# A change to a kernel

A Trainium2 kernel in Tile. Each change is traced through the code before it is run; then its result is given, and at the end why.

## The inputs

From the reference program:

~~~python
D_MODEL = 1024
BATCH = 1
SEQ = 1024
DEPTH = 1
MIX_WIDTH = D_MODEL
HG_WIDTH = MIX_WIDTH // 2
HG_HEAD_DIM = 128
HG_HEADS = HG_WIDTH // HG_HEAD_DIM
GL_WIDTH = MIX_WIDTH - HG_WIDTH
GL_HEADS = 4
GL_DV = GL_WIDTH // GL_HEADS
GL_DK = GL_DV // 2
GL_QK = GL_HEADS * GL_DK
GATE_RANK = 16
GATE_TAU = 16.0
CHUNK = 16
N_GROUPS = 8
EXPERTS_PER_GROUP = 8
N_EXPERTS = N_GROUPS * EXPERTS_PER_GROUP
TOP_K = 2
D_EXPERT = D_MODEL // 2
MOE_BLOCK = 128
DEEPNORM_ALPHA = (2.0 * DEPTH) ** 0.25
DEEPNORM_BETA = (8.0 * DEPTH) ** -0.25
LN_EPS = 1e-5
IN_SPLITS = (HG_WIDTH, HG_WIDTH, HG_WIDTH, HG_WIDTH, GL_QK, GL_QK, GL_WIDTH, GATE_RANK, GL_WIDTH)
IN_COLS = sum(IN_SPLITS)
kernel_name = 'hymba_hgrn2_gla_hmoe_deepnorm'
_drawn_inputs = setup_inputs
def setup_inputs(seed: int = 0) -> dict:
    key = jax.random.key(seed)
    ks = jax.random.split(key, 20)
    L = DEPTH
    f32 = jnp.float32
    def nrm(k, shape, scale):
        return jax.random.normal(k, shape, f32) * scale
    col_scale = jnp.concatenate([jnp.full((n,), DEEPNORM_BETA if i in (2, 6) else 1.0, f32)
                                 for i, n in enumerate(IN_SPLITS)])
    return {
        'x': nrm(ks[0], (BATCH, SEQ, D_MODEL), 1.0),
        'w_in': nrm(ks[1], (L, D_MODEL, IN_COLS), D_MODEL ** -0.5) * col_scale,
        'w_a2': nrm(ks[2], (L, GATE_RANK, GL_QK), GATE_RANK ** -0.5),
        'b_a': nrm(ks[3], (L, GL_QK), 0.1),
        'lb_logits': nrm(ks[4], (L + 1, HG_WIDTH), 0.5),
        'norm_h': 1.0 + nrm(ks[5], (L, HG_WIDTH), 0.02),
        'norm_g': 1.0 + nrm(ks[6], (L, GL_WIDTH), 0.02),
        'w_out': nrm(ks[7], (L, MIX_WIDTH, D_MODEL), MIX_WIDTH ** -0.5 * DEEPNORM_BETA),
        'ln1_g': 1.0 + nrm(ks[8], (L, D_MODEL), 0.02),
        'ln1_b': nrm(ks[9], (L, D_MODEL), 0.02),
        'w_group_router': nrm(ks[10], (L, D_MODEL, N_GROUPS), D_MODEL ** -0.5),
        'w_expert_router': nrm(ks[11], (L, D_MODEL, N_EXPERTS), D_MODEL ** -0.5),
        'w_gate': nrm(ks[12], (L, N_EXPERTS, D_MODEL, D_EXPERT), D_MODEL ** -0.5 * DEEPNORM_BETA),
        'w_up': nrm(ks[13], (L, N_EXPERTS, D_MODEL, D_EXPERT), D_MODEL ** -0.5 * DEEPNORM_BETA),
        'w_down': nrm(ks[14], (L, N_EXPERTS, D_EXPERT, D_MODEL), D_EXPERT ** -0.5 * DEEPNORM_BETA),
        'ln2_g': 1.0 + nrm(ks[15], (L, D_MODEL), 0.02),
        'ln2_b': nrm(ks[16], (L, D_MODEL), 0.02),
    }
def setup_inputs(seed=0):
    import zlib
    import numpy as np
    out = dict(_drawn_inputs(seed))
    spreads = {}
    factors = {'w_a2': 2.684,
     'b_a': 6.441,
     'norm_h': 8.0,
     'norm_g': 8.0,
     'ln1_g': 2.947,
     'ln1_b': 2.803,
     'ln2_g': 2.863,
     'ln2_b': 2.858}
    for name, (base, spread) in spreads.items():
        noise = np.random.default_rng([zlib.crc32(name.encode()), seed]).standard_normal(out[name].shape)
        drawn = base * np.exp(spread * noise) if base else spread * noise
        out[name] = __import__('jax').numpy.asarray(drawn.astype(out[name].dtype))
    for name, factor in factors.items():
        out[name] = (out[name] * factor).astype(out[name].dtype)
    return out
~~~

## The kernel

This version passes the check below. Parts that the changes do not touch are left out, as marked.

~~~python
from contextlib import ExitStack
from types import SimpleNamespace
import numpy as np
import concourse.bass as bass
import concourse.tile as tile
from concourse import mybir
from concourse._compat import with_exitstack
F32 = mybir.dt.float32
F32R = mybir.dt.float32r
BF = mybir.dt.bfloat16
I32 = mybir.dt.int32
AF = mybir.ActivationFunctionType
# ... lines 13 to 16 left out
D = 1024
NT = T // 128
KT = D // 128
# ... lines 20 to 23 left out
GP = 4
NG = NE // (2 * GP)
# ... lines 26 to 42 left out
    c[:, C_SL128:C_SL128 + 128] = p[None, :]
    c[:, C_TOK:C_TOK + 8] = 128 * np.arange(8)[None, :] + p[:, None] + 1
    c[:, C_TOKN:C_TOKN + 8] = c[:, C_TOK:C_TOK + 8] - BIG
    c[:, C_I8:C_I8 + 8] = np.arange(8)[None, :]
    c[:, C_BLK:C_BLK + NOV] = np.arange(NOV)[None, :]
    return c
@with_exitstack
def mixer_moe_kernel(ctx: ExitStack, tc: tile.TileContext, x_in, xT_in, wf_in, wv_in, wvg_in, wa2_in,
                     cols_in, wout_in, ln_in, wr_in, wg_in, wu_in, wd_in, const_in, out):
    nc = tc.nc
    npair = NE // 2
    V, S, G, PE = nc.vector, nc.scalar, nc.gpsimd, nc.tensor
    cpool = ctx.enter_context(tc.tile_pool(name="consts", bufs=1))
    voap = ctx.enter_context(tc.tile_pool(name="voa", bufs=1))
    dram = ctx.enter_context(tc.tile_pool(name="dram", bufs=1, space=bass.MemoryType.DRAM))
    cst = cpool.tile([128, C_MSK], F32, name="cst")
    cols = cpool.tile([128, 66], F32, name="cols")
    ident = cst[:, C_ID:C_ID + 128]
    VO = [voap.tile([128, NT, 4, 128], F32, name="VO0"), None]
    def vo(ts, h):
# ... lines 63 to 68 stand in the diff
        pad = dict(padded_shape=[128, 2 * NT])
        ve = pool.tile([128, n], F32, name=nm + "ve", **pad)
        V.tensor_scalar(ve, var, EPS, None, op0=OP.add)
        y = pool.tile([128, n], F32, name=nm + "y", **pad)
        t = pool.tile([128, n], F32, name=nm + "t", **pad)
        V.tensor_scalar(t.bitcast(I32), ve.bitcast(I32), 1, None, op0=OP.logical_shift_right)
        V.tensor_scalar(y.bitcast(I32), t.bitcast(I32), -1.0, float(0x5F3759DF), op0=OP.mult, op1=OP.add)
        for _ in range(3):
            V.tensor_tensor(t, y, y, OP.mult)
            V.scalar_tensor_tensor(t, t, -0.5, ve, op0=OP.mult, op1=OP.mult)
            V.scalar_tensor_tensor(y, t, 1.5, y, op0=OP.add, op1=OP.mult)
        return y
    def after(a, b, reason, kind=mybir.DependencyClass.Sync):
        tc.add_manual_dep(a.ins, b.ins.name, mybir.DependencyInfo(kind, mybir.DependencyReason.DATA), reason=reason)
    def order(a, b, reason):
        after(a, b, reason, mybir.DependencyClass.NoSync)
    xpool = tc.alloc_tile_pool(name="xT", bufs=1, side="right")
    xh = xpool.tile([128, KT, T], F32R, name="xh")
    xl = xpool.tile([128, KT, T], F32R, name="xl")
# ... lines 88 to 114 left out
    queue, wts, heads = [], {}, []
    done, count, cur, limit = [0], [0], [None], [0]
    def weights(i, parts=2):
        if queue[i][0] is None:
# ... lines 119 to 124 left out
        def part(j):
            ks = slice(j * m, j * m + m)
            raw = wst.tile([128, m, 128], F32, name="wr", bufs=2)
            nc.sync.dma_start(raw, queue[i][0][:, ks])
# ... lines 129 to 131 left out
    def block(i):
        hi, lo = wts.pop(i)
        pieces = queue[i + 1][2](i + 1) if i + 1 < len(queue) else []
        made = 0
        for n in range(2):
            ps = ps_proj.tile([128, 512], F32, name="pp")[:hi.shape[-1]]
            ts = slice(n * 512, (n + 1) * 512)
            for k in range(KT):
                terms = [(hi, xh), (hi, xl)] + ([(lo, xh)] if lo is not None else [])
                for j, (w, x_) in enumerate(terms):
# ... lines 142 to 146 left out
                    if k == KT - 1 and j == len(terms) - 1:
                        queue[i][1](ps, ts)
                    yield
        for _, piece in pieces:
            piece()
    free, whole = set(), []
    def homes_of(g, j):
        if g < 2:
            if j == 0:
                whole[:] = [voap.tile([128, KT, 512], F32R, name="VO1")]
# ... lines 157 to 161 left out
    def v_weights(i):
        g, src = queue[i][3], queue[i][0]
# ... lines 164 to 176 left out
    def v_block(i):
        w = wts.pop(i)
        g = queue[i][3]
        if g == 2:
            VO[1] = voap.tile([128, NT, 4, 128], F32, name="VO1")
        pieces = queue[i + 1][2](i + 1)
        made = 0
        for b in range(NT // 2):
            ps = ps_proj.tile([128, 2, 256], F32, name="pp")
            for half in range(2):
                for t in range(2):
                    ts = slice((2 * b + t) * 128, (2 * b + t + 1) * 128)
                    for k in range(4 * half, 4 * half + 4):
# ... lines 190 to 201 left out
        for _, p_ in pieces:
            p_()
    def step():
        if cur[0] is None:
            if done[0] == limit[0]:
                return False
            cur[0] = (v_block if queue[done[0]][3] is not None else block)(done[0])
        try:
            next(cur[0])
# ... lines 211 to 216 left out
    def fill(n):
        end = count[0] + n
        while count[0] < end and step():
            pass
    def need(i):
        while done[0] <= i and step():
            pass
# ... lines 224 to 248 left out
    def put(name, src, evac):
        at[name] = len(queue)
        queue.append((src, evac, weights, None))
# ... lines 252 to 255 left out
    def put_v(g):
        at[f"v{g}"] = len(queue)
        queue.append(((wv_in[g] if g < 3 else wvg_in)[:, :, 0:256], None, v_weights, g))
# ... lines 259 to 274 left out
    def first_blocks():
# ... lines 276 to 284 left out
        def load_w(E, w, i):
            E.dma_start(raw[w][:, ks(i)], queue[w][0][:, ks(i)])
# ... lines 287 to 307 left out
        nc.sync.dma_start(cols, cols_in)
        nc.sync.dma_start(cst, const_in[:, :C_MSK])
        for i in range(2):
# ... lines 311 to 316 left out
            if i == 0:
                order(c, early_x, "x goes first")
        for i in range(2):
            for q in range(4):
                order(lower(q, i, 2), up, "the upper parts go first")
# ... lines 322 to 324 left out
        banks = [[ps_proj.tile([128, 512], F32, name="pp") for _ in range(2)] for _ in range(2)]
        def products(n, w, k, own, cs=slice(0, 512)):
# ... lines 327 to 331 left out
            else:
                PE.matmul(banks[n][w], hi[:, k], xl[:, k, ts], start=False, stop=(k == KT - 1))
                if k == KT - 1:
                    out_ = queue[w][1](banks[n][w], ts)
                    if n == w == 0:
                        order(out_, cast, "x goes first")
        for c0, c1 in ((0, 128), (128, 256), (256, 512)):
            for k in range(KT)[ks(0)]:
                products(0, 0, k, True, slice(c0, c1))
        for own in (True, False):
            for i in range(2):
                for w in range(own and i == 0, 2):
                    for k in range(KT)[ks(i)]:
                        products(0, w, k, own)
        for w in range(2):
            for own in (True, False):
                for k in range(KT):
                    products(1, w, k, own)
        done[0] = 2
        for _, piece in v_weights(2):
            piece()
    def setup():
        ac = g1.tile([128, 512], F32, name="acc")
        mskf, gar = ac[:, 0:160], ac[:, 256:384].rearrange("p (k n) -> p k n", n=16)
# ... lines 356 to 361 stand in the diff
        V.tensor_tensor(sm, cols[:, 0:4], cols[:, 4:8], OP.max)
        V.tensor_tensor(e0, cols[:, 0:4], sm, OP.subtract)
        V.tensor_tensor(e1, cols[:, 4:8], sm, OP.subtract)
        S.activation(e0, e0, AF.Exp)
        S.activation(e1, e1, AF.Exp)
        V.tensor_tensor(e1, e0, e1, OP.add)
        V.reciprocal(e1, e1)
        V.tensor_tensor(lb, e0, e1, OP.mult)
        V.tensor_scalar(oml, lb, -1.0, 1.0, op0=OP.mult, op1=OP.add)
        V.tensor_copy(mski, mskf)
        V.tensor_copy(msk0, mskf[:, 0:32])
        for t_ in Ab:
            G.memset(t_, 0.0)
        G.memset(ones, 1.0)
        S.copy(gahl[:, :, 0:16], gar)
        V.tensor_tensor(gahl[:, :, 16:32], gar, gahl[:, :, 0:16], OP.subtract)
    ready = {}
    carried = []
    def prepare(u):
        k, q = kq[u]
        lg = g1.tile([128, T], F32, name="lg")
        P = g1.tile([128, T], F32, name="P")
        ready[u] = q, k, lg, P
        if u < 4:
            V.tensor_scalar(k, k, oml[:, u:u + 1], lb[:, u:u + 1], op0=OP.mult, op1=OP.add)
            S.activation(lg, k, AF.Ln)
            yield
            V.tensor_scalar(k, k, -1.0, 1.0, op0=OP.mult, op1=OP.add)
        else:
            p = u - 4
            ba = cols[:, 8 + p:9 + p]
            e = g2.tile([128, T], F32, name="d")
            for n in range(4):
                ts = slice(n * 256, (n + 1) * 256)
                zp_ = bank()[:, 0:256]
                r = slice(32 * n, 32 * n + 32)
                PE.matmul(zp_, wa2[r, p * 128:(p + 1) * 128], gaT[r], start=True, stop=True)
                S.activation(e[:, ts], zp_, AF.Abs, bias=ba)
                V.tensor_scalar(lg[:, ts], zp_, ba, 0.0, op0=OP.add, op1=OP.min)
                if n % 2:
                    yield
            S.activation(e, e, AF.Exp, scale=-1.0)
            S.activation(e, e, AF.Ln, bias=1.0)
            G.tensor_tensor(lg, lg, e, OP.subtract)
        yield
        for c in range(NT):
            cs = slice(c * 128, (c + 1) * 128)
            V.tensor_tensor_scan(P[:, cs], ones, lg[:, cs], 0.0, OP.mult, OP.add)
            if c % 2:
                yield
    def second(a, li):
        return a.rearrange("p c (n two h) -> p c n two h", two=2, h=1 << li)[:, :, :, 1] if li else a
    def gla(u):
# ... lines 415 to 422 left out
        def masked(sps, li):
            for hh in range(nh):
                if li == 0:
                    V.tensor_tensor(acc[:, hh], sps[hh], msk0[:, None, :].to_broadcast([128, NT, 32]), OP.mult)
                else:
                    m = second(mski[:, None, 32 * li:32 * li + 32], li)
                    V.copy_predicated(second(acc[:, hh], li), m.to_broadcast([128, NT, 16 >> li, 1 << li]),
# ... lines 430 to 433 left out
        def level(li):
# ... lines 435 to 449 left out
            else:
# ... lines 451 to 454 left out
                V.tensor_tensor(b4(e), b4(P), Pv[:, :, 0, h - 1:h].to_broadcast([128, nb, 2 * h]), OP.subtract)
# ... lines 456 to 460 left out
        def scores(li):
            Kt, Qt = kqs.pop(li)
            if li < 5:
# ... lines 464 to 471 left out
                if li == 4:
                    for hh in range(nh):
                        for j in range(4):
                            d_ = slice(32 * j, 32 * j + 32)
                            (G.tensor_copy if hh == 0 else S.copy)(A[hh][d_, :, d_], acc[d_, hh])
# ... lines 477 to 507 left out
        def decayed_q():
# ... lines 509 to 511 left out
            order(V.tensor_copy(gdec, QI.rearrange("p (c i) -> p c i", i=128)[:, :, 127]), made[6], "scores go first")
            order(V.tensor_tensor(QI, q, QI, OP.mult), made[6], "scores go first")
        def decayed_k():
            d = dd["k"] = g1.tile([128, T], F32, name="lg")
            dd["KLt"] = g1.tile([128, NT, 128], F32, name="KLt")
            V.tensor_tensor(d.rearrange("p (c i) -> p c i", i=128), Pc, Pc[:, :, 127:128].to_broadcast([128, NT, 128]),
                            OP.subtract)
            decay = S.activation(d, d, AF.Exp, scale=-sc)
            if h0 == 0:
                order(decay, heads[-1], "the next weights go first")
            order(V.tensor_tensor(d, k, d, OP.mult), made[4], "scores go first")
        def turn_k(half):
            tp = bank4()
            for i in range(4):
                c = half * 4 + i
                PE.transpose(tp[:, i], dd["k"][:, c * 128:(c + 1) * 128], ident)
            S.copy(dd["KLt"][:, half * 4:half * 4 + 4], tp)
        def states():
            ups = [bank4() for _ in range(2)]
# ... lines 531 to 541 left out
        def outputs(half):
            if not osb:
                osb.extend(g2.tile([128, NT, 128], F32, name="osb") for _ in range(nh))
                ssq.append(small.tile([128, 2, NT], F32, name="ssq")[:, :nh])
            ops = [bank4() for _ in range(nh)]
            for i in range(4):
                c = 4 * half + i
                for hh in range(nh):
                    if c:
                        PE.matmul(ops[hh][:, i], dd["QI"][rows[hh], c * 128:(c + 1) * 128], St[rows[hh], c - 1],
                                  start=(i == (half == 0)), stop=False)
            for i in range(4):
                c = 4 * half + i
                for hh in range(nh):
                    PE.matmul(ops[hh][:, i], A[hh][:, c], vo(c, h0 + hh), start=False, stop=(i == 3))
            for hh in range(nh):
                for i in range(4):
                    junk = small.tile([128, 128], BF, name="junk")
                    c = 4 * half + i
                    S.activation(junk, ops[hh][:, i], AF.Square, accum_out=ssq[0][:, hh, c:c + 1])
                V.tensor_copy(osb[hh][:, 4 * half:4 * half + 4], ops[hh])
        def norm():
# ... lines 564 to 566 left out
            for hh in range(nh):
                V.tensor_tensor(osb[hh], osb[hh], rs[:, hh, :, None].to_broadcast([128, NT, 128]), OP.mult)
        def turn_o(hh):
            gain = cols[:, 10 + h0 + hh:11 + h0 + hh]
            for half in range(2):
                tp = bank4()
                for i in range(4):
                    PE.transpose(tp[:, i], osb[hh][:, half * 4 + i], ident)
                V.tensor_scalar(vo(slice(half * 4, half * 4 + 4), h0 + hh), tp, gain, None, op0=OP.mult)
        return SimpleNamespace(level=level, scores=scores, decayed_q=decayed_q, decayed_k=decayed_k, turn_k=turn_k,
                               states=states, outputs=outputs, norm=norm, turn_o=turn_o, nh=nh, v=f"v{h0 // 2}")
    def mixer():
        limit[0] = at["g6"]
        for i in range(12):
            PE.matmul(zp, zt[:, 0:128], zt, start=True, stop=True)
        first_blocks()
        setup()
        for _ in prepare(0):
            pass
        old, un = None, gla(0)
        for li in range(3):
            un.level(li)
# ... lines 589 to 595 stand in the diff
            un.level(3)
            un.level(4)
            un.decayed_k()
            fill(18 if two else 26)
            un.scores(1)
            un.level(5)
            if two:
                fill(18)
            un.scores(2)
            un.level(6)
            un.decayed_q()
            free.add(u)
            fill(18 if two else 26)
            if old:
                old.turn_o(0)
            un.scores(3)
            if two:
                fill(18)
                if old.nh == 2:
                    old.turn_o(1)
                for half in range(2):
                    un.turn_k(half)
            un.scores(4)
            fill(18 if two else 26)
            if not two:
                for half in range(2):
                    un.turn_k(half)
            un.scores(5)
            un.scores(6)
# ... lines 625 to 652 stand in the diff
    tb = ctx.enter_context(tc.tile_pool(name="tables", bufs=1, reuse_waits="tile"))
    rank = tb.tile([128, NT, 2], F32, name="rank")
    gatev = tb.tile([128, NT, 2], F32, name="gatev")
    oh12 = tb.tile([128, 2, NT, NE], BF, name="oh12")
    oh1, oh2 = oh12[:, 0], oh12[:, 1]
    msum = tb.tile([128, NE], F32, name="msum")
    trib = tb.tile([128, 128], BF, name="trib")
    oneb = tb.tile([128, 128], BF, name="oneb")
    V.tensor_copy(trib, cst[:, C_TRI:C_TRI + 128])
    V.memset(oneb, 1.0)
    V.memset(msum, 0.0)
    first_slot = lambda n: cst[0:n, C_I8:C_I8 + 8, None].to_broadcast([n, 8, 8])
    V.tensor_copy(msum[0:1].rearrange("p (g e) -> p g e", g=8), first_slot(1))
    gidx = tb.tile([128, 2 * NG], I32, name="gidx")
    rtok = tb.tile([128, 2 * NG], F32, name="rtok")
    sidx = tb.tile([128, 2], I32, name="sidx")
    places = tb.tile([128, NE // 2], F32, name="places")
    place = tb.tile([128, 128], BF, name="place")
    by_place = cst[:, C_SL128:C_SL128 + 128].rearrange("p (k j h q) -> p h k q j", k=2, j=4, h=2)
# ... lines 672 to 678 left out
    def load_wout(k, raws, bufs=None):
        for c in range(0, D, 512):
# ... lines 681 to 685 left out
    W1N, W2N = 4, 4
    w2p = ctx.enter_context(tc.tile_pool(name="w2", bufs=W2N, reuse_waits="tile"))
    for k in range(0, KT, 2):
        wt = w2p.tile([128, 2, 2, D], F32R, name="w2u")
# ... lines 690 to 692 left out
    def split(t, half):
        ot = VO[half][:, t].rearrange("p h d -> p (h d)")
# ... lines 695 to 697 left out
        G.tensor_tensor(ol, ot, oh, OP.subtract)
        return oh, ol
    with tc.tile_pool(name="wor", bufs=4, reuse_waits="tile") as wor:
# ... lines 701 to 703 left out
    fill(1000)
    psA.close()
    wst.release()
    xpool.release()
    rp = b1.enter_context(tc.tile_pool(name="rp", bufs=2, reuse_waits="tile"))
    sp2 = b1.enter_context(tc.tile_pool(name="sp2", bufs=2, reuse_waits="tile"))
    wr = rp.tile([128, KT, 72], F32, name="wr", bufs=1)
    S.dma_start(wr, wr_in)
    w1p = ctx.enter_context(tc.tile_pool(name="w1", bufs=W1N, side="right", reuse_waits="tile"))
    preR = tc.alloc_tile_pool(name="preR", bufs=1, side="right", reuse_waits="tile")
    rows = preR.tile([128, 4, 2, 512], F32, name="w3u")
    rt = [rows[:, t] for t in range(4)]
    rt += [VO[0][:, 2 * t:2 * t + 2].rearrange("p a h d -> p a (h d)") for t in range(4)]
    units = []
    for e in range(0, NE, 2):
        units += [(w_, e + (b ^ (e // 2 % 2))) for w_ in (wg_in, wu_in, wd_in) for b in range(2)]
    NU = 6 * npair
    utile = {}
    def load_unit(i):
        if i >= NU:
# ... lines 724 to 735 stand in the diff
            pend.append((t, sv))
            return None
        cuts = (0, 1, 2, 3) if i == NU - 1 else (0, 4, 6, KT) if i == NU - 3 else (0, 2, 4) if src is wd_in else (0, 4, KT)
        both = pend[-1], (t, sv)
        for a_, b_ in zip(cuts, cuts[1:]):
            for t_, s_ in both:
                d = nc.sync.dma_start(t_[:, a_:b_], s_[:, a_:b_])
        for n in range(2) if i == NU - 1 else ():
            for t_, s_ in both:
                ns = slice(n * 512, (n + 1) * 512)
# ... lines 746 to 753 stand in the diff
    ps_h = psB.enter_context(tc.tile_pool(name="ps_h", bufs=4, space=PSUM))
    ps_xt = psB.enter_context(tc.tile_pool(name="ps_xt", bufs=2, space=PSUM))
    ps_l = psB.enter_context(tc.tile_pool(name="ps_l", bufs=1, space=PSUM))
    ps_t = psB.enter_context(tc.tile_pool(name="ps_t", bufs=1, space=PSUM))
    tabp = ps_t.tile([128, NE], F32, name="tabp")
    def router(t):
        lt = lgt.pop(t)
        el = lt[:, 8:72].rearrange("p (g e) -> p g e", g=8)
        tl = lambda n, w, d=F32: sp2.tile([128, w], d, name=n)
        gm, gi = tl("gm", 8), tl("gi", 8, mybir.dt.uint32)
        V.max(gm, lt[:, 0:8])
        V.max_index(gi, gm, lt[:, 0:8])
        og = tl("og", 8)
        V.tensor_tensor(og, cst[:, C_I8:C_I8 + 8], gi[:, 0:1].to_broadcast([128, 8]), OP.not_equal)
        sel = sp2.tile([128, 8, 8], F32, name="sel")
        V.scalar_tensor_tensor(sel, og[:, :, None].to_broadcast([128, 8, 8]), -3e38, el, op0=OP.mult, op1=OP.add)
        sl = sel.rearrange("p g e -> p (g e)")
        em, ei = tl("em", 8), tl("ei", 8, mybir.dt.uint32)
        V.max(em, sl)
        V.max_index(ei, em, sl)
        rtop[t] = V.tensor_tensor(oh12[:, :, t], expert[:, None, :].to_broadcast([128, 2, NE]),
                                  ei[:, 0:2, None].to_broadcast([128, 2, NE]), OP.is_equal)
# ... lines 776 to 779 left out
        count = lambda: V.tensor_tensor(msum, msum, m, OP.add)
        fin = tl("fin", 1)
        order(V.tensor_tensor(fin, ei[:, 1:2], ei[:, 0:1], OP.is_gt), mop, "the ranks' product goes first")
# ... lines 783 to 786 left out
        def gates(behind=None):
# ... lines 788 to 799 left out
            if behind:
                for o in ops:
                    order(o, behind, "the rows that are to be fetched go first")
# ... lines 803 to 806 left out
    def ranks(t, E=V):
# ... lines 808 to 813 left out
        wide = lambda a: a[:, :, None, None].to_broadcast([128, 2, 2, 32])
# ... lines 815 to 825 left out
        V.tensor_tensor(so, slots[:, None, :].to_broadcast([128, 2, CAP]),
                        rank[:, t, :, None].to_broadcast([128, 2, CAP]), OP.is_equal)
# ... lines 828 to 845 left out
    def w_out(t, half, ohl, behind=None):
        oh, ol = ohl
        hpt[t] = [ps_h.tile([128, 512], F32, name="hp") for _ in range(2)]
        for part, n in [(i, n) for i in range(2) for n in range(2)] if behind else [(None, 0), (None, 1)]:
            hp = hpt[t][n]
            ns = slice(n * 512, (n + 1) * 512)
            for i in range(4) if part is None else (2 * part, 2 * part + 1):
                k = 4 * half + i
# ... lines 854 to 857 left out
                if behind and i == 1 - n:
                    order(end, behind, "the router of the tile before goes first")
# ... lines 860 to 863 left out
    def norm1(t):
# ... lines 865 to 869 left out
        first = t % 2 == 0 and t < NT - 2
        if first:
            mvs[t + 1] = sp2.tile([128, 2, 2], F32, name="mv", bufs=2)
        mv2 = mvs[t + 1] if first else mvs.pop(t) if t < NT - 2 else sp2.tile([128, 1, 2], F32, name="mv1", bufs=2)
        V.bn_aggr(mv2[:, 0 if first else mv2.shape[1] - 1], st.rearrange("p a b -> p (a b)"))
        if first:
# ... lines 876 to 880 left out
        V.tensor_scalar(ve, var, EPS, None, op0=OP.add)
        V.tensor_scalar(g.bitcast(I32), ve.bitcast(I32), 1, None, op0=OP.logical_shift_right)
        V.tensor_scalar(hv, var, EPS, -0.5, op0=OP.add, op1=OP.mult)
        V.tensor_scalar(nrs.bitcast(I32), g.bitcast(I32), -1.0, float(0x5F3759DF - 2 ** 31), op0=OP.mult, op1=OP.add)
        for _ in range(3):
# ... lines 886 to 895 left out
    def scaled_rows(t):
        r = rt[t]
        rs, nm, _ = stats[t]
# ... lines 899 to 901 left out
    def logits(t):
        r = rt[t]
        tps = []
        for half in range(2):
            tp = ps_xt.tile([128, 4, 128], F32, name="xtp")
            for i in range(4):
                PE.transpose(tp[:, i], r[:, half, i * 128:(i + 1) * 128], ident)
            tps.append(tp)
        lp = (ps_h.tile([128, 512], F32, name="hp") if t > NT - 3 else ps_l.tile([128, 72], F32, name="lp"))[:, :72]
        for half in range(2):
            xt = rp.tile([128, 4, 128], F32, name="xt", bufs=2)
            S.copy(xt, tps[half])
            for i in range(4):
                c = half * 4 + i
                end = PE.matmul(lp, xt[:, i], wrg[:, c], start=(c == 0), stop=(c == KT - 1))
        rs, nm, _ = stats[t]
# ... lines 918 to 920 left out
        else:
            G.tensor_tensor(lg, csb[:, 0], nm.to_broadcast([128, 72]), OP.mult)
            G.tensor_tensor(lg, lg, csb[:, 1], OP.add)
        V.scalar_tensor_tensor(lg, lp, rs, lg, op0=OP.mult, op1=OP.add)
# ... lines 925 to 927 left out
    xa, xb = [rp.tile([128, 4, 128], F32, name="xt", bufs=2).rearrange("p a b -> p (a b)") for _ in range(2)]
    lnc = cols[:, 18:34].rearrange("p (a k) -> p a k", a=2)
    wrb = [x_[:, 0:288].rearrange("p (k n) -> p k n", n=72) for x_ in (xa, xb)]
    for i, w_ in enumerate(wrb):
        ks = slice(4 * i, 4 * i + 4)
        V.tensor_tensor(w_, wr[:, ks], lnc[:, 1, ks, None].to_broadcast([128, 4, 72]), OP.mult)
# ... lines 934 to 936 left out
    V.tensor_tensor(wrg, wr, lnc[:, 0, :, None].to_broadcast([128, KT, 72]), OP.mult)
# ... lines 938 to 954 left out
    for i in range(2):
        after(load_unit(i), ld, "the first rows of x go before weights that are needed later")
    for t in range(NT):
# ... lines 958 to 960 left out
        if t == 2:
            load_unit(2)
        if t == 4:
            load_unit(3)
# ... lines 965 to 973 left out
    for i in (6, 7):
        load_unit(i)
    stored = set()
    for t in range(NT):
        last = t == NT - 1
        second = split(t, 1)
        if last:
            load_unit(10)
# ... lines 982 to 999 left out
        if t == 4:
            load_unit(4)
    for i in (8, 9):
        load_unit(i)
# ... lines 1004 to 1006 left out
    rows_of = {(0, 0): xgs[0], (0, 1): xgs[1], (1, 0): xgs[2]}
    ln1, ln2 = [], []
    gates = router(t)
    for i, o in enumerate(ranks(t - 1, G)):
        order(o, newton[-6 + 2 * i], "between the steps of the last tile's norm")
        order(newton[-5 + 2 * i], o, "between the steps of the last tile's norm")
# ... lines 1013 to 1018 left out
    first = V.tensor_scalar(sidx, tokf[:, 0:2], -1.0, None, op0=OP.add)
    gates(first)
    so, rhs = rst[t]
    V.tensor_tensor(rhs[:, :, :, 1], oh12[:, :, t].rearrange("p j (a b) -> p j b a", b=2),
                    gatev[:, t, :, None, None].to_broadcast([128, 2, 2, 32]), OP.mult)
    gt = ps_l.tile([128, 72], F32, name="lp")[:, 0:32]
    table_part(1, gt)
    order(V.tensor_copy(gcol, tabp[:, 32:64]), first, "the rows that are to be fetched go first")
    tabs = V.tensor_tensor(gcol, gcol, gt, OP.add)
    own = tb.tile([128, NE // 2], F32, name="own")
    order(V.tensor_tensor(own, noff, tokf, OP.add), tabs, "the tables go first")
    fin = tb.tile([128, NE // 2], BF, name="fin")
    V.tensor_scalar(fin, own, BIG, None, op0=OP.is_lt)
    infront = tb.tile([128, NE // 2], BF, name="infront")
    quads = lambda a_: a_.rearrange("p (g q) -> p g q", q=GP)
# ... lines 1034 to 1036 left out
    V.tensor_copy(rtok.rearrange("p (g c) -> p g c", c=2)[:, :, 1], quads(own)[:, :, GP - 1])
    V.tensor_scalar(gidx.rearrange("p (g c) -> p g c", c=2)[:, :, 1], quads(own)[:, :, GP - 1], -1.0, None, op0=OP.add)
# ... lines 1039 to 1042 left out
    ps_c = mp.enter_context(tc.tile_pool(name="ps_c", bufs=4, space=PSUM))
    ps_x = mp.enter_context(tc.tile_pool(name="ps_x", bufs=2, space=PSUM))
    m1 = ctx.enter_context(tc.tile_pool(name="m1", bufs=1, reuse_waits="tile"))
    for xg in (xgs[2], xgs[0]):
        G.memset(xg, 0.0)
    mw = ctx.enter_context(tc.tile_pool(name="mw", bufs=2, reuse_waits="tile"))
    preL = tc.alloc_tile_pool(name="preL", bufs=1, reuse_waits="tile")
    def gather(dst, idx):
        return G.indirect_dma_start(out=dst, out_offset=None, in_=x1d,
                             in_offset=bass.IndirectOffsetOnAxis(ap=idx, axis=0),
                             bounds_check=T - 1, oob_is_err=False)
    def scatter(dst, idx, src, rows):
        return G.indirect_dma_start(out=dst, out_offset=bass.IndirectOffsetOnAxis(ap=idx, axis=0),
                             in_=src, in_offset=None, bounds_check=rows - 1, oob_is_err=False)
    def turned(products, halves, dst=None):
        xt = (xts if dst is None else dst).rearrange("p (c s) -> p c s", c=KT)
        for half in halves:
            tp = ps_x.tile([128, 4, 128], F32, name="tp")
            for i in range(4):
                products(tp[:, i], half * 4 + i)
            for i in range(4):
                c = half * 4 + i
                S.activation(xt[:, c], tp[:, i], AF.Identity, bias=cols[:, 42 + c:43 + c], scale=cols[:, 34 + c:35 + c])
        return xt
    def transposed(src, dst=None):
        sv = src.rearrange("p (k c) -> p c k", c=KT)
        return turned(lambda o, c: PE.transpose(o, sv[:, c], ident), (0, 1), dst)
# ... lines 1070 to 1079 left out
    def hidden(sg, ahead=()):
        hp = ps_x.tile([128, 4, 128], F32, name="tp")
        sv = sg.rearrange("p (k c) -> p c k", c=4)
        for c in range(4):
            PE.transpose(hp[:, c], sv[:, c], ident)
        hT = mw.tile([128, 4, 128], F32, name="hT", bufs=1)
        turn = ends["turn"] = V.tensor_copy(hT, hp)
        for o in ahead:
            order(o, turn, "the hidden rows go first")
        return hT
    def hidden_halves(sg):
        sv = sg.rearrange("p (k c) -> p c k", c=4)
        hT = mw.tile([128, 4, 128], F32, name="hT", bufs=1)
        for half, copy in enumerate((V.tensor_copy, S.copy)):
            cs = slice(2 * half, 2 * half + 2)
            hp = ps_x.tile([128, 2, 128], F32, name="tp")
            for i in range(2):
                PE.transpose(hp[:, i], sv[:, 2 * half + i], ident)
# ... lines 1098 to 1103 left out
    def norm2(o, stats_of, w, root=None):
# ... lines 1105 to 1118 left out
        for _ in range(1 if root else 3):
# ... lines 1120 to 1123 left out
        return V.scalar_tensor_tensor(o, o, rs, w[1], op0=OP.mult, op1=OP.add)
# ... lines 1125 to 1138 left out
    def gained(E, o):
        first = E.tensor_tensor(o, o, ln1[0], OP.mult)
        E.tensor_tensor(o, o, ln1[1], OP.add)
        return first
    def spread_in(col, w=None):
        n = col.shape[-1]
        w = mw.tile([128, n, 128], F32, name="sg", bufs=1) if w is None else w.rearrange("p (a b) -> p a b", a=n)
        V.tensor_tensor(w, ident[:, None, :].to_broadcast([128, n, 128]), col[:, :, None].to_broadcast([128, n, 128]),
                        OP.mult)
        return w
    def spread_out(w, name, pool):
        n = w.shape[1]
        tp = ps_x.tile([128, n, 128], F32, name="tp")
        PE.matmul(tp.rearrange("p a b -> p (a b)"), one1.to_broadcast([128, 128]), w.rearrange("p a b -> p (a b)"),
# ... lines 1153 to 1156 left out
    def slot_tokens(g):
        return spread_out(spread_in(tokf[:, GP * g:GP * g + GP]), "trow", mw)
# ... lines 1159 to 1163 left out
        V.scalar_tensor_tensor(places, tp, 1.0, fin, op0=OP.add, op1=OP.mult)
    def first_rows(g):
        for _ in first_rows_of(g):
            pass
    def first_rows_of(g):
        tp = ps_x.tile([128, 1], F32, name="tp")
        for q in range(GP - 1):
            col = slice(GP * g + q, GP * g + q + 1)
# ... lines 1172 to 1175 left out
            PE.matmul(tp, m, tokf[:, col], start=(q == 0), stop=(q == GP - 2))
# ... lines 1177 to 1180 left out
    def classes(p):
        return (0, 1) if p % GP < GP - 1 else (1,)
    def fetch_rows(g, cs=(0, 1)):
        return [gather(rows_of[g % 2, c], gidx[:, 2 * g + c:2 * g + c + 1]) for c in cs][0]
    def split_rows(g, c, E, rest=None, behind=None):
        x = rows_of[g % 2, c].rearrange("p (k c) -> p c k", c=KT)
# ... lines 1187 to 1190 left out
        if behind:
            order(cast, behind, "the gate goes first")
        first = E.tensor_tensor(rest, x, b0, OP.subtract)
        second = S.copy(b1, rest)
        ends[g] = E.tensor_tensor(b2, rest, b1, OP.subtract)
        return first, second, ends[g]
    def pickers(p):
        g, ms = p // GP, []
        for c in classes(p):
            m = mw.tile([128, 128], BF, name="pick", bufs=4)
            V.tensor_scalar(m, trow[0][:, p % GP], rtok[:, 2 * g + c:2 * g + c + 1], None, op0=OP.is_equal)
            ms += [(parts[:, c, i], m) for i in range(3)]
        return ms
    def adders(p):
        m = ring.tile([128, 2, 128], F32R, name="adds", bufs=1)
        V.tensor_scalar(m, grow[0], tokf[:, p:p + 1], None, op0=OP.is_equal)
        return m
    def add_rows(p, m):
        g, q = divmod(p, GP)
        if q == 0:
            sums[g] = [[ps_c.tile([128, 512], F32, name="cp") for _ in range(2)] for _ in range(2)]
        for c in classes(p):
            for n in range(2):
# ... lines 1214 to 1220 stand in the diff
        if g == NG - 1 and c:
            for n in range(2):
                V.bn_stats(st[:, n], cps[n])
            norm2(xg, st, ln2, cps)
        else:
            for n in range(2):
                ns = slice(n * 512, (n + 1) * 512)
                V.scalar_tensor_tensor(xg[:, ns], xg[:, ns], ALPHA, cps[n], op0=OP.mult, op1=OP.add)
                V.bn_stats(st[:, n], xg[:, ns])
            norm2(xg, st, ln2)
        outs.append(scatter(out, gidx[:, 2 * g + c:2 * g + c + 1], xg, T))
        return outs[-1]
    ys, outs, sums, ends, trow, grow = {}, [], {}, {}, [], []
    first = gather(xgs[2], sidx[:, 0:1])
    G.memset(one1, 1.0)
    G.memset(xgs[1], 0.0)
# ... lines 1237 to 1248 stand in the diff
                      utile[6 * p + 4 + b][:, c, n * 512:(n + 1) * 512], start=(c == 0), stop=(c == 3))
    def pairs():
        nonlocal ring, home, parts, evacuated
        last = npair - 1
        def rows_by(p, u, dst, xt, between={}):
            for c in range(KT):
                for b in range(2):
                    PE.matmul(dst[64 * b:64 * b + 64], xt[:, c, 64 * b:64 * b + 64], utile[6 * p + u + b][:, c],
                              start=(c == 0), stop=(c == KT - 1))
                if c in between:
                    between[c]()
            for b in range(2):
                load_after(6 * p + u + b)
        def gate(p, gp):
            sg = mw.tile([128, FF], F32, name="sg", bufs=1)
            return sg, S.activation(sg, gp, AF.Silu)
        def all_scaled(p, yps):
            ys[p] = ring.tile([128, 2, D], F32R, name="y")
            return [scaled(yps, n, gcol[:, p:p + 1], ys[p][:, 0], ys[p][:, 1]) for n in range(2)][-1]
        def next_rows(g):
            for c in range(2):
                order(gained(G, rows_of[g % 2, c]), ends[g], "the next group's rows go first")
# ... lines 1271 to 1280 left out
        sg, _ = gate(0, gp)
# ... lines 1282 to 1285 left out
        rows_by(0, 2, up, xt, {4: lambda: next(firsts)})
        next(firsts, None)
# ... lines 1288 to 1292 left out
        def turns():
            next(firsts)
            hT.append(hidden(sg))
            next(firsts, None)
            order(ends["turn"], ends["own"], "the first rows' numbers go first")
        rows_by(1, 0, gp, xt1, {4: turns})
        hT = hT[0]
        wslot = spread_in(tokf[:, 0:GP], xts[:, 0:512])
        wrow = spread_in(rtok[:, 0:2], xts[:, 512:768])
        sg, _ = gate(1, gp)
        yps = [ps_c.tile([128, 512], F32, name="cp") for _ in range(2)]
# ... lines 1304 to 1306 left out
        preL.release()
        preR.release()
        home = ctx.enter_context(tc.tile_pool(name="home", bufs=1, side="right", reuse_waits="tile"))
        parts = home.tile([128, 2, 3, KT, 128], BF, name="parts")
        ring = ctx.enter_context(tc.tile_pool(name="ring", bufs=1, reuse_waits="tile"))
        rows_of[1, 1] = ring.tile([128, D], F32, name="rows")
        evacuated = all_scaled(0, yps)
        low = split_rows(0, 0, V, rows_of[1, 1])
        order(low[0], evacuated, "the sums of the pair before go first")
        order(split_rows(0, 1, G)[1], low[1], "the tile whose rest is there first goes first")
        up = ps_g.tile([128, FF], F32, name="gu")
        rows_by(1, 2, up, xt1)
        V.tensor_tensor(sg, sg, up, OP.mult)
        trow[:] = [spread_out(wslot, "trow", mw)]
        hT = hidden(sg, [low[2]])
        picks = pickers(2)
        yps = [ps_g.tile([128, 512], F32, name="gu") for _ in range(2)]
        for n in range(2):
            for c in range(4):
                down(1, yps, hT, n, c)
        grow[:] = [spread_out(wrow, "grow", ring)]
        adds = adders(0)
        picked(picks, (0,))
        add_rows(0, adds)
        last_rows = fetch_rows(1, (1,))
        order(fetch_rows(1, (0,)), last_rows, "the rows that are known first go first")
# ... lines 1333 to 1340 stand in the diff
                next_rows(g)
            if p > 2 and q > 1 and g + 1 < NG:
                split_rows(g + 1, q - 2, G)
            if p < last:
                picks = pickers(p + 1)
            if p == last:
                gp = ps_x.tile([128, FF], F32, name="tp")
                add_rows(p - 1, adds)
                own = [mw.tile([128, 128], F32, name="own") for _ in range(2)]
                V.tensor_scalar(own[0], grow[0][:, 1], tokf[:, p:p + 1], None, op0=OP.is_equal)
                V.tensor_scalar(own[1], ident, ALPHA, None, op0=OP.mult)
                for n in range(2):
                    PE.matmul(sums[g][1][n], own[1], rows_of[g % 2, 1][:, n * 512:(n + 1) * 512], start=False, stop=False)
            else:
                gp = ps_g.tile([128, FF], F32, name="gu")
            up = ps_g.tile([128, FF], F32, name="gu")
            rows_by(p, 0, gp, xt)
# ... lines 1358 to 1365 stand in the diff
                order(G.drain(), outs[-1], "the rows that are complete go first")
            rows_by(p, 2, up, xt)
            V.tensor_tensor(sg, sg, up, OP.mult)
            if p < last:
                picked(picks, (0,))
# ... lines 1371 to 1376 stand in the diff
            for n in range(2) if p < last - 1 else ():
                for c in range(4):
                    down(p, yps, hT, n, c)
                if n == 0:
                    xt = picked(picks, (1,))
                    if q == 2 and g + 1 < NG:
                        trow[:] = [slot_tokens(g + 1)]
                scaled(yps, n, gcol[:, p:p + 1], ys[p][:, 0], ys[p][:, 1])
            if p > last - 2:
                if p < last:
                    xt = picked(picks, (1,))
                for c in range(4):
                    for n in range(2):
                        down(p, yps, hT, n, c)
                if p < last:
                    for n in range(2):
                        scaled(yps, n, gcol[:, p:p + 1], ys[p][:, 0], ys[p][:, 1])
            if q == 0:
                grow[:] = [row_tokens(g)]
# ... lines 1396 to 1399 left out
            for b in range(2):
                load_after(6 * p + 4 + b)
            if p == npair // 2:
                count_check()
        y = ring.tile([128, 2, D], F32, name="y")[:, 0]
        S.mul(y[:, 0:512], yps[0], gcol[:, last:last + 1])
        V.tensor_scalar(y[:, 512:D], yps[1], gcol[:, last:last + 1], None, op0=OP.mult)
        for n in range(2):
            PE.matmul(sums[NG - 1][1][n], own[0], y[:, n * 512:(n + 1) * 512], start=False, stop=True)
        finish_rows(NG - 1, 1)
    ring = home = parts = evacuated = None
    with tc.manual_schedule(engines={mybir.EngineType.PE}):
        pairs()
    def block_tables():
# ... lines 1414 to 1425 left out
        V.tensor_scalar(nb, cnt, 0.0, None, op0=OP.is_gt)
# ... lines 1427 to 1435 left out
        for q in range(NOV // 16):
            cm = xts.rearrange("p (a b) -> p a b", b=NE)
            V.tensor_tensor(cm, inc[:, None, :].to_broadcast([128, 16, NE]),
                            blk[:, 16 * q:16 * q + 16, None].to_broadcast([128, 16, NE]), OP.is_le)
# ... lines 1440 to 1442 left out
        V.tensor_scalar(odd, oexp, 1, 1, op0=OP.logical_shift_right, op1=OP.bitwise_and)
# ... lines 1444 to 1453 left out
        V.tensor_scalar(fl, rk, float(OVB), None, op0=OP.is_ge)
# ... lines 1455 to 1457 left out
        for j, oh in enumerate((oh1, oh2)):
            pr = mw.tile([128, NT, NE], F32, name="sg", bufs=1)
            V.tensor_tensor(pr, oh, st_[:, None, :].to_broadcast([128, NT, NE]), OP.mult)
# ... lines 1461 to 1481 left out
    def block(i):
        ei = nc.values_load(oexp[0:1, bass.ds(i, 1)], engines=(mybir.EngineType.SP,), min_val=0, max_val=NE - 1,
                            skip_runtime_bounds_check_because="counts of compares with 63 experts' ends")
# ... lines 1485 to 1500 left out
        wt = w2p.tile([128, 4, D], F32, name="w2u")
# ... lines 1502 to 1510 left out
    def block_sums():
        for t in range(NT):
# ... lines 1513 to 1517 left out
            gained(V, z)
# ... lines 1519 to 1525 left out
            for o in outs:
                after(d, o, "the general path's rows go over the others")
    nfl = nc.values_load(over[0:1, 0:1], min_val=0, max_val=1, skip_runtime_bounds_check_because="a maximum of compares")
    with tc.For_i(0, nfl):
# ... lines 1530 to 1532 left out
        nblk = nc.values_load(onum[0:1, 0:1], min_val=0, max_val=NOV,
                              skip_runtime_bounds_check_because="2048 assignments in blocks of 128 and 64 experts")
# ... lines 1535 to 1571 left out
def kernel(**inputs):
# ... lines 1573 to 1581 left out
    args.append(nc.dram_tensor("out_0_dram", (T, D), F32, kind="ExternalOutput").ap())
# ... lines 1583 to 1585 left out
    return np.asarray(r.results[0]["out_0_dram"]).reshape(1, T, D)
~~~

## The check

Each version is built for the chip and then run in the instruction-level simulator with its race detector on. The run must end, and the outputs must be finite and agree with the reference within bounds. A version can fail by a data race, a semaphore race, a deadlock, NaN or inf, wrong values, a read of memory that it has not written, or a refusal by the build. The simulator fills memory that was never written with NaN and refuses most reads of bytes that still belong to an earlier tile. Tile gives a tile its slot at its first write; tiles of one tag take their slots in the order in which the code first writes them, while other ready work may be reordered; a deadlock over slots is found when the kernel is built.

## Change 1, to the kernel above

~~~diff
--- before.py
+++ after.py
@@ -63,6 +63,7 @@
         return VO[h // 4][:, ts, h % 4]
     x1d = dram.tile([T, D], F32, name="x1d")
     yd = dram.tile([2 * T, D], F32, name="yd")
+    lnd = dram.tile([4, D], F32, name="lnd")
     lb = cpool.tile([128, 4], F32, name="lb")
     oml = cpool.tile([128, 4], F32, name="oml")
     def rstd_of(pool, var, n, nm):
@@ -356,6 +357,8 @@
         nc.sync.dma_start(mskf, const_in[:, C_MSK:])
         nc.sync.dma_start(gar, wvg_in[:, :, 256:272])
         nc.sync.dma_start(wa2, wa2_in)
+        for j in range(4):
+            nc.sync.dma_start(lnd[j].rearrange("(q c) -> q c", c=8), cols_in[:, 34 + 8 * j:42 + 8 * j])
         sm = small.tile([128, 4], F32, name="sm", bufs=1)
         e0 = small.tile([128, 4], F32, name="e0", bufs=1)
         e1 = small.tile([128, 4], F32, name="e1", bufs=1)
@@ -589,7 +592,11 @@
         fill(76)
         for u in range(6):
             two = un.nh == 2
-            fill(12)
+            if old:
+                for half in range(2):
+                    old.outputs(half)
+            else:
+                fill(12)
             un.scores(0)
             if old:
                 old.norm()
@@ -625,28 +632,23 @@
             need(at[un.v])
             fill(26 if not two else 14 if u < 5 else 12)
             un.states()
-            steps = iter(())
+            old = un
             if u < 5:
                 need(at[f"q{u + 1}"])
-                steps = prepare(u + 1)
-            next(steps, None)
-            fill(34 if u < 5 else 20)
-            next(steps, None)
-            un.outputs(0)
-            for _ in steps:
-                pass
-            old = un
-            if u < 5:
+                for _ in prepare(u + 1):
+                    pass
                 un = gla(u + 1)
                 for li in range(3):
                     un.level(li)
-            fill(34 if u < 5 else 20)
-            old.outputs(1)
+            fill(80 if u < 5 else 40)
+        for half in range(2):
+            old.outputs(half)
         old.norm()
         fill(34)
+        limit[0] = len(queue)
+        fill(20)
         for hh in range(2):
             old.turn_o(hh)
-        limit[0] = len(queue)
     with tc.manual_schedule(engines={mybir.EngineType.PE}):
         mixer()
         gl.close()
@@ -724,12 +726,16 @@
             return None
         src, e = units[i]
         shape = [128, 4, D] if src is wd_in else [128, KT, FF]
-        r = i if i < 4 else (i - 2) if i < 10 else (i - 3) % (W1N + W2N)
-        pool, name = ((preR if i == 4 else preL, "w3u") if i in (4, 5) else (voap, "VO1") if i == 10 else
+        r = i if i < 4 else (i - 2) if i < 10 else (i - 3 - (i > 19)) % (W1N + W2N)
+        pool, name = ((preR if i == 4 else preL, "w3u") if i in (4, 5) else (voap, "VO1") if i in (10, 19) else
                       (w1p, "w1u") if r < W1N else (w2p, "w2u"))
         t = pool.tile(shape, F32, name=name)
         sv = src[e].rearrange("(p c) n -> p c n", c=4 if src is wd_in else KT)
         utile[i] = t
+        if i in (8, 9):
+            for c in range(0, KT, 2):
+                d = nc.sync.dma_start(t[:, c:c + 2], sv[:, c:c + 2])
+            return d
         if i < NU - NSPL:
             return nc.sync.dma_start(t, sv)
         if i % 2 == 0:
@@ -746,8 +752,8 @@
                 d = nc.sync.dma_start(t_[:, 3, ns], s_[:, 3, ns])
         return d
     def load_after(i):
-        if i not in (4, 5, 10):
-            load_unit(i + W1N + W2N + (3 if i < 4 else 1 if i < 10 else 0))
+        if i not in (4, 5, 19):
+            load_unit(i + W1N + W2N + (3 if i < 4 else 1 if i < 19 else 0))
     pend = []
     NSPL = 12
     psB = ExitStack()
@@ -1214,7 +1220,8 @@
                 for i in range(2):
                     PE.matmul(sums[g][c][n], m[:, c], ys[p][:, i, n * 512:(n + 1) * 512], start=(q == 0 and i == 0),
                               stop=(q == GP - 2 + c and i == 1))
-        return finish_rows(g, q - GP + 2) if q > GP - 3 else None
+        if g and q > GP - 3:
+            finish_rows(g, q - GP + 2)
     def finish_rows(g, c):
         xg, cps = rows_of[g % 2, c], sums[g][c]
         st = mw.tile([128, 2, 6], F32, name="st")
@@ -1237,12 +1244,13 @@
     after(load_unit(5), first, "the rows of the first pair go before weights that are needed later")
     def load_vectors():
         lns = voap.tile([128, 4, D], F32, name="VO1")
-        for j in range(4):
-            nc.sync.dma_start(lns[0:1, j].rearrange("o (q c) -> o q c", c=8), cols_in[None, :, 34 + 8 * j:42 + 8 * j])
+        G.memset(lns, 0.0)
+        nc.sync.dma_start(lns[0:128:32], lnd[None].to_broadcast([4, 4, D]))
         ln1.extend(lns[:, j] for j in range(2))
         ln2.extend(lns[:, j] for j in range(2, 4))
+    def spread_vectors():
         for w in ln1 + ln2:
-            G.partition_broadcast(w, w[0:1])
+            V.stream_shuffle(w, w, [0] * 32)
     def down(p, yps, hT, n, c):
         for b in range(2):
             PE.matmul(yps[n][64 * b:64 * b + 64], hT[:, c, 64 * b:64 * b + 64],
@@ -1333,8 +1341,8 @@
         evacuated = all_scaled(1, yps)
         xt = picked(picks, (1,))
         adds = adders(1)
-        load_after(11)
-        load_vectors()
+        for u in (10, 11):
+            load_after(u)
         for p in range(2, npair):
             g, q = divmod(p, GP)
             if q == 1:
@@ -1358,8 +1366,12 @@
             sg, silu = gate(p, gp)
             if p == 2:
                 split_rows(1, 0, G, behind=silu)
+            if p == 3:
+                load_vectors()
+            if p == 4:
+                spread_vectors()
                 for c in range(2):
-                    order(gained(V, rows_of[0, c]), evacuated, "the sums of the pair before go first")
+                    gained(G, rows_of[0, c])
             if p == last:
                 order(S.activation(mw.tile([128, 1], F32, name="zve"), one1, AF.Sqrt), silu, "one table, then the other")
             if p == last - 1:
@@ -1371,6 +1383,9 @@
             hT = (hidden if p < last - 1 else hidden_halves)(sg)
             if p < last:
                 add_rows(p - 1, adds)
+            if p == 4:
+                for c in range(2):
+                    finish_rows(0, c)
             yps = [ps_g.tile([128, 512], F32, name="gu") for _ in range(2)]
             if p < last:
                 ys[p] = ring.tile([128, 2, D], F32R, name="y")
~~~

### Trace

1. The hunks, in order.
- H1 adds the DRAM tile `lnd`, [4, D] fp32.
- H2: `setup` fills `lnd[j]` from `cols_in[:, 34 + 8 * j:42 + 8 * j]`, four DRAM-to-DRAM DMAs on the sync queue.
- H3 and H4 move both `outputs` halves of unit u to the top of trip u+1, run `prepare(u + 1)` whole, change the fills and raise `limit[0]` before the last `turn_o`. Touched: tags "lg", "P", "d", "osb", `bank4()`, `A`, `St`, `dd["QI"]`, `vo`.
- H5: unit 19 joins unit 10 on tag "VO1"; `r` shifts for i > 19; units 8 and 9 load in four pieces.
- H6 changes the `load_after` offsets and exclusions.
- H7: `add_rows` no longer finishes group 0.
- H8: `lns` ("VO1") is memset on GpSimd, loaded by a broadcast DMA into partitions 0, 32, 64, 96, and spread by `V.stream_shuffle`.
- H9 calls `load_after(10)` and drops the early `load_vectors()`.
- H10: `load_vectors` at p = 3; `spread_vectors` and `gained(G, ...)` at p = 4.
- H11: `finish_rows(0, c)` at p = 4.

2. Is each unit loaded once? `W1N + W2N` is 8. `load_after(i)` loads 11..14 for i = 0..3, 15..18 for i = 6..9, 19..27 for i = 10..18, nothing for 19, and 28 onward for i = 20 onward. Units 0..10 are loaded directly. The sequence has no gap and no repeat. The call for 10 comes from `for u in (10, 11)`.

3. Does each load take the pool that its trigger frees?
- Unit 11: r = 0, w1, freed by unit 0. Unit 15: r = 4, w2, freed by unit 6 (r = 4).
- Unit 19 follows unit 10 in "VO1".
- Unit 20: r = 16 % 8 = 0, w1, freed by unit 11. Unit 24: r = 4, freed by 15. Unit 27: r = 7, freed by 18 (r = 7).
- Unit 28: r = 0, freed by 20. From there i and i + 8 share r.

Units 8 and 9 are `wu_in`, shape [128, 8, FF], so pieces c = 0, 2, 4, 6 cover the tile. Their return value is unused in `for i in (8, 9)`. The ring stays consistent.

4. "VO1" has one slot (`bufs=1`). First writes come as unit 10, unit 19, `lns`. Unit 10 is read by `down(1, ...)`, all before `load_after(10)`. Unit 19 is 6·3 + 1, read by `rows_by(3, 0, gp, xt)`, which is written before `load_vectors()` at p = 3. The memset needs the slot only after those matmuls. Those matmuls need `xt` from `picked` at p = 2, which rests on `split_rows(0, ...)`, traced earlier. Unit 19 and `lns` are both 16 KiB a partition. No cycle arises here.

5. Who writes `lns` before it is read? `G.memset(lns, 0.0)` covers all 128 partitions, so the shuffle reads no unwritten byte. The DMA then writes rows 0, 32, 64, 96. `lnd` is written in `setup`, and as a pool tile its read is ordered after those four DMAs. Element q·8 + c of `lnd[j]` is `cols_in[q, 34 + 8j + c]`, the layout of the removed load. The destination `lns[0:128:32]` steps partitions in dim 0. The Trainium skill (DMA: Bandwidth & Descriptors) says the partition is taken from dim 0 only and that a source may repeat, so the form fits both rules. How the builder treats the step of 32 is not printed.

6. `V.stream_shuffle(w, w, [0] * 32)` is meant to copy lane 0 of each group of 32 into the group. The Trainium skill (VectorE: DVE Perf Modes) lists the shuffle as a 32-way permute with only a 1× mode, so the split-port overlap trap does not apply. The source lane is overwritten with its own value. Both operands are SBUF and start at partition 0.

7. Readers of `ln1` and `ln2`: `gained(G, rows_of[0, c])` and `finish_rows(0, c)` at p = 4, both after `spread_vectors()`. `next_rows` runs at q == 1, first at p = 5. With `if g and ...`, `add_rows(2)` at p = 3 and `add_rows(3)` at p = 4 finish nothing. Group 1 finishes at p = 7 and p = 8. The lists are filled before any use.

8. PSUM "cp", `bufs=4`: `sums[0]` holds all four banks until `finish_rows(0, c)` at p = 4. `sums[1]` is first written by `add_rows(4)` at p = 5, later in PE order, and the finish needs only `add_rows(3)` and the gains. The banks come back in time.

9. Is `rows_of[0, c]` refilled for group 2 before group 0 is finished? Group 2's rows are first used by `split_rows(2, 0, G)` at p = 6. The `fetch_rows` call for them is in lines left out. At p = 4 the line `grow[:] = [row_tokens(g)]` and the left-out lines 1396 to 1399 follow the new finish. `finish_rows(0, 1)` stood at this same place before (inside `add_rows(3)` at p = 4), so a fetch into `rows_of[0, 1]` was already later. Only `finish_rows(0, 0)` moves by a trip. A separate fetch of class 0 between the two places cannot be excluded from the printed lines.

10. The mixer. `old.outputs` of unit u now runs after `prepare(u + 1)` and levels 0..2 of u+1, and before `un.scores(0)`. In the old order `outputs(1)` already came after those levels, so `A`, `St` and `QI` of the old unit were alive there; `outputs(0)` reads the same tiles. `A` is rewritten at `scores(4)` and `St` at `states()`, both later. `old.norm()` still follows both halves, and `turn_o` overwrites `vo` after `outputs` has read it. The trip u = 5 closes with both halves after the loop.

11. Slot pressure in the mixer. `prepare` allocates "lg", "P" and, for u + 1 ≥ 4, "d" in `g2`, all before `outputs(0)` now. If `QI` shares tag "d", it is held until `outputs(1)`, which in the old order also followed all of `prepare` and three levels, so the count of live tiles is unchanged. The allocation of `QI` is in lines left out. The "osb" tiles are first written later than before, after the earlier unit's `turn_o`. `old.outputs` between `level(2)` and `scores(0)` needs only finished work.

12. `limit[0] = len(queue)` with `fill(20)` lets gate blocks from "g6" on start before the last `turn_o`. Their evacuation lines are left out. Tile orders overlapping accesses by trace order, and nothing printed shows them touching `vo(·, 6)` or `vo(·, 7)`. Values depend on that unseen evacuation only if it multiplies into `vo`, which the printed lines do not show.

13. Weighing. No certain fault was found. The open points rest on unseen lines: the fetch for group 2, the gate evacuation, and the builder's handling of the strided destination. The riskiest new access is the in-place shuffle of `lns`, closed by `G.memset(lns, 0.0)` and by `load_vectors()` standing after the last reader of unit 19. The forecast is a pass.

Verdict before the run: it passes the check (chance of passing: 66 in 100).

### Result

The version passed the check. It also gave the right result on a Trainium2 chip.

## Why change 1 passed

A near version read memory that it had not written, or went out of bounds:

~~~text
RuntimeError: Attempt to read data for sbuf tensor VO1_7235 (id: 702) accessed memory that's potentially conflicting with
  - VO1_7064 (line 732, id: 681)
~~~

From that version to this one:

~~~diff
--- before.py
+++ after.py
@@ -1245,4 +1245,5 @@
     def load_vectors():
         lns = voap.tile([128, 4, D], F32, name="VO1")
+        G.memset(lns, 0.0)
         nc.sync.dma_start(lns[0:128:32], lnd[None].to_broadcast([4, 4, D]))
         ln1.extend(lns[:, j] for j in range(2))
~~~

The weakest place is `V.stream_shuffle(w, w, [0] * 32)`, whose input names all 128 partitions of `lns`. The DMA into `lns[0:128:32]` writes only partitions 0, 32, 64 and 96. The other 124 lie in the single "VO1" slot, last held by unit 19, also 16 KiB a partition.

The deciding rule is the simulator's, stated in the check and shown by the message: most reads of bytes that still belong to an earlier tile are refused. `G.memset(lns, 0.0)` writes the whole tile under its new name before the DMA and the shuffle. The removed `G.partition_broadcast(w, w[0:1])` read only the loaded row and needed no such cover.

The near version lacks only that memset. The message names no instruction. `VO1_7235` is likely `lns` as the shuffle reads it, and `VO1_7064` likely unit 19 from `t = pool.tile(shape, F32, name=name)`. With a mask of zeros the stale partitions would likely not reach the output on a chip; that is not run.

The weight ring also holds: `load_after` loads 11 to 14, then 15 to 27, then 28 onward, each into the pool its trigger frees.

The trace in hindsight. The forecast was right. Step 5 decided it by asking who writes `lns` before the shuffle and closing on the memset; step 4 placed that memset after the readers of unit 19.

Steps 9, 11 and 12 rested on left-out lines: the fetch for group 2, the allocation of `QI`, and the gate evacuation. Step 10's claim on where `A` and `St` are rewritten did so in part. Step 6 assumed the meaning of the shuffle's mask. The pass and the chip run settle these for the tested inputs, and show that the stepped destination `lns[0:128:32]` builds and lands correctly.

To carry over. When a read of one row of a tile is replaced by an instruction whose input names all partitions, such as an in-place shuffle, check that every named partition is written under the new tile's name first, above all where the tile takes over a slot of a shared tag.
